# A change to a kernel

A Trainium2 kernel in Tile for eight cores. Each change is traced through the code before it is run; then its result is given, and at the end why.

## The inputs

From the reference program:

~~~python
D_MODEL = 1024
BATCH = 1
SEQ = 512
DEPTH = 1
CONV_WIDTH = D_MODEL
CONV_K = 3
RET_HEADS = 4
RET_QK_DIM = D_MODEL // RET_HEADS
RET_V_DIM = 2 * RET_QK_DIM
RET_QK = RET_HEADS * RET_QK_DIM
RET_V = RET_HEADS * RET_V_DIM
CHUNK = 128
ROPE_BASE = 10000.0
D_FF = -(-8 * D_MODEL // (3 * 256)) * 256
EPS = 1e-6
IN_SIZES = (CONV_WIDTH, CONV_WIDTH, CONV_WIDTH, RET_QK, RET_QK, RET_V, RET_V, D_MODEL, D_MODEL)
N_IN = sum(IN_SIZES)
kernel_name = "hybrid_shortconv_retention_gated_block"
_drawn_inputs = setup_float32
def setup_float32(seed: int = 0) -> dict:
    key = jax.random.key(0)
    ks = jax.random.split(key, 16)
    f32 = jnp.float32
    def normal(k, shape, scale):
        return jax.random.normal(k, shape, f32) * scale
    def gain(k, shape):
        return 1.0 + 0.05 * jax.random.normal(k, shape, f32)
    base_logit = jnp.log(2.0 ** (5.0 + jnp.arange(RET_HEADS, dtype=f32)) - 1.0)
    return {
        "x": jax.random.normal(ks[0], (BATCH, SEQ, D_MODEL), f32),
        "g_mix": gain(ks[1], (DEPTH, D_MODEL)),
        "w_in": normal(ks[2], (DEPTH, D_MODEL, N_IN), D_MODEL ** -0.5),
        "w_conv": normal(ks[3], (DEPTH, CONV_K, CONV_WIDTH), CONV_K ** -0.5),
        "dec_f": base_logit[None] + 0.01 * jax.random.normal(ks[4], (DEPTH, RET_HEADS), f32),
        "dec_b": base_logit[None] + 0.01 * jax.random.normal(ks[5], (DEPTH, RET_HEADS), f32),
        "g_ret": gain(ks[6], (DEPTH, RET_V)),
        "w_a_out": normal(ks[7], (DEPTH, CONV_WIDTH, D_MODEL), CONV_WIDTH ** -0.5),
        "w_r_out": normal(ks[8], (DEPTH, RET_V, D_MODEL), RET_V ** -0.5),
        "w_o": normal(ks[9], (DEPTH, D_MODEL, D_MODEL), D_MODEL ** -0.5),
        "g_ffn": gain(ks[10], (DEPTH, D_MODEL)),
        "w_ff_gate": normal(ks[11], (DEPTH, D_MODEL, D_FF), D_MODEL ** -0.5),
        "w_ff_up": normal(ks[12], (DEPTH, D_MODEL, D_FF), D_MODEL ** -0.5),
        "w_ff_down": normal(ks[13], (DEPTH, D_FF, D_MODEL), D_FF ** -0.5),
        "g_final": gain(ks[14], (D_MODEL,)),
    }
def setup_float32(seed=0):
    import zlib
    import numpy as np
    out = dict(_drawn_inputs(seed))
    spreads = {}
    factors = {'g_ret': 3.725}
    for name, (base, spread) in spreads.items():
        noise = np.random.default_rng([zlib.crc32(name.encode()), seed]).standard_normal(out[name].shape)
        drawn = base * np.exp(spread * noise) if base else spread * noise
        out[name] = __import__('jax').numpy.asarray(drawn.astype(out[name].dtype))
    for name, factor in factors.items():
        out[name] = (out[name] * factor).astype(out[name].dtype)
    return out
def setup_inputs():
    return {k: jnp.asarray(v).astype(jnp.bfloat16) for k, v in setup_float32(0).items()}
~~~

## The kernel

This version passes the check below.

~~~python
import numpy as np
import concourse.bass as bass
import concourse.tile as tile
from concourse import mybir
from concourse.libnrt import PhysicalAddress
from concourse.replica_groups import get_dma_mask_from_physical, logical_to_physical_core_id
BF = mybir.dt.bfloat16
F32 = mybir.dt.float32
ACT = mybir.ActivationFunctionType
OP = mybir.AluOpType
EPS = 1e-6
NWARM = 4
NSEM1, NSEM2 = 16, 17
GROUPS = [list(range(8))]
XC, GB, GC, Q0, K0, V0, GS, GA, GR = 0, 1024, 2048, 3072, 4096, 5120, 7168, 9216, 10240
def input_shard_spec():
    return {}
def _rope_tables():
    d = 256
    freqs = 10000.0 ** (-np.arange(0, d, 2, dtype=np.float32) / d)
    ang = np.arange(512, dtype=np.float32)[:, None] * freqs[None, :]
    cs = np.stack([np.cos(ang).T, np.sin(ang).T], axis=1)
    return np.stack([cs / 16, cs])
def kernel(tc, ins, outs):
    nc = tc.nc
    out = outs[0]
    w_in = ins["w_in"]
    import ml_dtypes
    rope_d = nc.inline_tensor(_rope_tables().astype(ml_dtypes.bfloat16), name="rope_tab")
    vpid = nc.vector.partition_id()
    with (
        tc.sbuf_pool(name="cp", bufs=1) as cp,
        tc.sbuf_pool(name="wk", bufs=2) as wk,
        tc.psum_pool(name="pmm", bufs=6) as pmm,
        tc.psum_pool(name="psm", bufs=2) as psm,
        tc.manual_schedule(),
    ):
        def sb(shape, dt, name):
            return cp.tile(shape, dt, name=name)
        def rsqrt(o, mean_square):
            nc.gpsimd.tensor_scalar(o, mean_square, EPS, None, op0=OP.add)
            nc.gpsimd.tensor_tensor(o, o, mhalf[:, 0 : o.shape[-1]], op=OP.pow)
        qk = sb([128, 2, 2, 2, 256], BF, "qk")
        v_own, v_par = sb([128, 4, 256], BF, "v_own"), sb([128, 4, 256], BF, "v_par")
        gs_par = sb([128, 2, 256], BF, "gs_par")
        a_all = [sb([128, 8, 128], BF, f"a_all{h}") for h in range(2)]
        r_all = [sb([128, 4, 256], BF, "r_all00"), sb([128, 4, 256], BF, "r_all01"), sb([128, 4, 512], BF, "r_all1")]
        m_all = [[sb([128, 4, 128], BF, f"m_all{h}{m}") for m in range(2)] for h in range(2)]
        x2_all = sb([128, 2, 4, 4, 128], BF, "x2_all")
        x2o = sb([128, 2, 2, 128], BF, "x2o")
        ss_all = [sb([128, 8, 1], F32, f"ss_all{h}") for h in range(2)]
        f_all = [[sb([128, 8, 256], BF, f"f_all{h}{f}") for f in range(2)] for h in range(2)]
        fs_all = sb([128, 8, 3, 128], BF, "fs_all")
        o_all = [sb([128, 8, 128], BF, f"o_all{i}") for i in range(4)]
        os_all = [sb([128, 8, 1], F32, f"os_all{i}") for i in range(4)]
        shared1 = [t[:] for t in [qk, v_par, gs_par, *a_all, *r_all, *m_all[0], *m_all[1], ss_all[0]]]
        shared1 += [x2_all[:, m, :, 0:3:2, :] for m in range(2)]
        shared2 = [t[:] for t in [x2o, ss_all[1], *f_all[0], *f_all[1], fs_all, *o_all, *os_all]]
        shared2 += [x2_all[:, m, :, 1:4:2, :] for m in range(2)]
        ld = nc.sync.dma_start
        ld2 = nc.scalar.dma_start
        dec = sb([128, 2, 4], BF, "dec")
        rows = sb([8, 128], BF, "rows")
        rows2 = sb([9, 128], BF, "rows2")
        x_sb = sb([128, 4, 1024], BF, "x_sb")
        xv = ins["x"][0, :, :].rearrange("(t p) c -> p t c", p=128)
        def wtile(name, n, k=8):
            return sb([128, k, n], BF, name)
        def wload(t, src):
            ld(out=t, in_=src.rearrange("(k p) c -> p k c", p=128))
        wqk, wv, wgs = wtile("wqk", 256), wtile("wv", 256), wtile("wgs", 256)
        wxc, wgc, wgb = (wtile(n, 128) for n in ("wxc", "wgc", "wgb"))
        wga, wgr, wa, wr, wo = wtile("wga", 256), wtile("wgr", 256), wtile("wa", 256), wtile("wr", 256, 16), wtile("wo", 256)
        xo = sb([128, 2, 256], BF, "xo")
        wg, wu = (wtile(n, 256) for n in ("wg", "wu"))
        wgs2, wus2 = (wtile(n, 384) for n in ("wgs2", "wus2"))
        wd = wtile("wd", 128, 22)
        rope = sb([128, 2, 512], BF, "rope")
        gfin = sb([128, 128], BF, "gfin")
        def xload(load, lo, hi, t0=0, t1=4):
            load(out=x_sb[:, t0:t1, lo:hi], in_=xv[:, t0:t1, lo:hi])
        dif = sb([128, 896], F32, "dif")
        dmid = dif[:, 384:512]
        def dif_part(lo, hi):
            nc.gpsimd.iota(
                dif[:, lo:hi],
                pattern=[[1, hi - lo]],
                base=lo - 384,
                channel_multiplier=-1,
                allow_small_or_imprecise_dtypes=True,
            )
        dif_part(384, 512)
        xload(ld, 0, 256, 0, 3)
        xload(ld2, 0, 256, 3, 4)
        nc.gpsimd.dma_start(out=rows[:], in_=ins["g_mix"][0, :].rearrange("(k p) -> k p", p=128))
        xload(ld2, 256, 512)
        xload(ld2, 512, 768)
        pid = nc.sync.partition_id()
        head = pid // 2
        par = pid % 2
        for i in range(2):
            wload(
                wqk[:, 4 * i : 4 * i + 4, :],
                w_in[0, i * 512 : i * 512 + 512, bass.ds(Q0 + head * 256 + par * 1024, 256)],
            )
            if i == 0:
                xload(ld, 768, 1024)
        wload(wv[:], w_in[0, :, bass.ds(V0 + pid * 256, 256)])
        ld(out=rope[:], in_=rope_d[bass.ds(par, 1), :, :, :].rearrange("o p a s -> (o p) a s"))
        wload(wxc[:], w_in[0, :, bass.ds(XC + pid * 128, 128)])
        wload(wgs[:], w_in[0, :, bass.ds(GS + pid * 256, 256)])
        wload(wgc[:], w_in[0, :, bass.ds(GC + pid * 128, 128)])
        ld(out=rows2[0:2, :], in_=ins["g_ffn"][0, bass.ds(head * 256, 256)].rearrange("(k p) -> k p", p=128))
        ld(out=rows2[2:5, :], in_=ins["w_conv"][0, :, bass.ds(pid * 128, 128)])
        ld(out=rows2[5:9, :], in_=ins["g_ret"][0, bass.ds(head * 512, 512)].rearrange("(k p) -> k p", p=128))
        def cols256(w):
            return w[0, :, bass.ds(head * 256, 256)]
        quad, quarter = pid // 4, pid % 4
        def ff_cols(n, at, width=256):
            return ins[n][0, :, bass.ds(at, width)]
        ff_own = quad * 1408 + quarter * 256
        ff_shared = quad * 1408 + 1024
        wz = sb([128, 512], BF, "wz")
        nc.vector.memset(wz[:], 0.0)
        def keep_warm(n):
            ps = psm.tile([128, 512], F32, name="sm")
            for _ in range(n):
                nc.tensor.matmul(ps[:], lhsT=wz[:, 0:128], rhs=wz[:], start=True, stop=True)
        keep_warm(NWARM)
        ones_b = sb([128, 128], BF, "ones_b")
        nc.vector.memset(ones_b[:], 1.0)
        onesf = sb([128, 128], F32, "onesf")
        nc.vector.memset(onesf[:], 1.0)
        mhalf = sb([128, 4], F32, "mhalf")
        nc.vector.memset(mhalf[:], -0.5)
        epsc = sb([128, 1], F32, "epsc")
        nc.vector.memset(epsc[:], EPS)
        dif_part(0, 384)
        dif_part(512, 896)
        nc.gpsimd.dma_start(out=dec[:, 0, :], in_=ins["dec_f"][0, :].partition_broadcast(128))
        nc.gpsimd.dma_start(out=dec[:, 1, :], in_=ins["dec_b"][0, :].partition_broadcast(128))
        identf = sb([128, 128], F32, "identf")
        nc.vector.tensor_scalar(identf[:], dmid, 0.0, None, op0=OP.is_equal)
        identt = sb([128, 128], BF, "identt")
        nc.vector.tensor_copy(identt[:], identf[:])
        ident = identt[:]
        ident2 = sb([128, 128], BF, "ident2")
        nc.vector.tensor_scalar(ident2[:], identf[:], 2.0, None, op0=OP.mult)
        lgt = sb([128, 2, 4], F32, "lgt")
        dummy = sb([128, 1], F32, "dummy")
        nc.scalar.activation(dummy[:], epsc[:], ACT.Softplus)
        dtab = sb([128, 896], BF, "dtab")
        lgh = sb([128, 3], F32, "lgh")
        dp = sb([128, 128], F32, "dp")
        dn_ = sb([128, 128], F32, "dn_")
        lgf, nb = lgh[:, 2:3], lgh[:, 1:2]
        sems, done_inc, sources = [], [0], []
        def open_collective(outs_, n):
            cm = tc.collective(replica_groups=GROUPS, shared_outs=outs_, sems=n)
            cc = cm.__enter__()
            sems[:] = list(cc.sems)
            done_inc[0] = 0
            sources.clear()
            return cm, cc, sems.pop(0)
        def close_collective():
            assert not sems, len(sems)
            cc.wait_inc(done, done_inc[0], acquire_for_writing=list(sources), block_collective=True)
            cm.__exit__(None, None, None)
        cm, cc, done = open_collective(shared1, NSEM1)
        def new_wait():
            return [sems.pop(0), 0, []]
        def settle(joint):
            cc.wait_inc(joint[0], joint[1], acquire=joint[2])
        def bcast(dst, src, repeat=None, rearrange=None, joint=None):
            s = joint[0] if joint else sems.pop(0)
            inc = cc.remote_dma_broadcast_einops(
                dst, src, remote_sem=s, repeat=repeat, rearrange=rearrange, local_sem=done
            )
            done_inc[0] += nc.gpsimd.remote_dma_broadcast_local_sem_inc
            sources.append(src)
            if joint:
                joint[1] += inc
                joint[2].append(dst)
            else:
                cc.wait_inc(s, inc, acquire=[dst])
        def to_partner(pick, acquire, joint=None):
            s = joint[0] if joint else sems.pop(0)
            n = 0
            for arm in tc.SwitchCoreId([mybir.EngineType.Pool], n=128):
                me = int(arm.logical) % 8
                phys = logical_to_physical_core_id(int(arm.logical) - me + (me ^ 1))
                pa = PhysicalAddress.from_phys(phys)
                mask = get_dma_mask_from_physical(arm.pa.phys, phys)
                n = bin(mask).count("1")
                dst, src = pick(me)
                cc.remote_dma(
                    dst, src, remote_sem=s, pid=pa.pnc, routing_id=arm.pa.rid, dma_engine_mask=mask, local_sem=done
                )
                sources.append(src)
            done_inc[0] += n
            if joint:
                joint[1] += n
                joint[2].extend(acquire)
            else:
                cc.wait_inc(s, n, acquire=acquire)
        def to_half(pick, acquire):
            s = sems.pop(0)
            for arm in tc.SwitchCoreId([mybir.EngineType.Pool], n=128):
                me = int(arm.logical) % 8
                peers = []
                for d in (2, 4, 6):
                    phys = logical_to_physical_core_id(int(arm.logical) - me + (me ^ d))
                    peers.append((get_dma_mask_from_physical(arm.pa.phys, phys), PhysicalAddress.from_phys(phys)))
                free, sends = 0xFFFF, []
                dst, src = pick(me)
                for mask, pa in sorted(peers, key=lambda m: bin(m[0]).count("1")):
                    own = [e for e in range(16) if (mask & free) >> e & 1]
                    own = sorted(own, key=lambda e: e // 4 % 2)[:4]
                    assert len(own) == 4
                    mask = sum(1 << e for e in own)
                    free &= ~mask
                    sends.append(
                        bass.RemoteDMATransfer(
                            src=bass.Src(src),
                            dst=bass.Dst(dst, rid=arm.pa.rid, pnc=pa.pnc, write_sem=s.sem),
                            dma_engine_mask=mask,
                        )
                    )
                cc.remote_dma_fused(sends, local_sem=done)
                sources.append(src)
            done_inc[0] += 12
            cc.wait_inc(s, 12, acquire=acquire)
        cols = sb([128, 17], F32, "cols")
        ptc = psm.tile([128, 8], BF, name="sm")
        hT = sb([128, 8, 512], BF, "hT")
        def transpose_t(k, pt, ts):
            for t in ts:
                nc.tensor.transpose(
                    pt[:, t * 128 : t * 128 + 128], x_sb[:, t, k * 128 : k * 128 + 128], ident
                )
        def scale_x(k, pt):
            if k % 2 == 0:
                nc.vector.tensor_scalar(hT[:, k, :], pt[:], cols[:, k : k + 1], None, op0=OP.mult)
            else:
                nc.scalar.activation(hT[:, k, :], pt[:], ACT.Copy, scale=cols[:, k : k + 1])
        def transpose_x(k):
            pt = pmm.tile([128, 512], BF, name="mm")
            transpose_t(k, pt, range(4))
            scale_x(k, pt)
        def proj_qk(j, i):
            for k in range(4 * i, 4 * i + 4):
                nc.tensor.matmul(
                    ps_qk[j][:],
                    lhsT=wqk[:, k, j * 128 : j * 128 + 128],
                    rhs=hT[:, k, :],
                    start=(k == 0),
                    stop=(k == 7),
                )
        pts = [pmm.tile([128, 512], BF, name="mm") for _ in range(2)]
        for k in range(2):
            transpose_t(k, pts[k], (0, 1, 2))
        transpose_t(0, pts[0], (3,))
        nc.tensor.transpose(ptc[:], rows[:], ident[0:8, 0:8])
        nc.vector.tensor_copy(cols[:, 0:8], ptc[:])
        scale_x(0, pts[0])
        transpose_t(1, pts[1], (3,))
        scale_x(1, pts[1])
        for k in range(2, 6):
            transpose_x(k)
        nc.scalar.activation(lgt[:], dec[:], ACT.Softplus, scale=-1.0)
        ps_qk = [pmm.tile([128, 512], F32, name="mm") for _ in range(2)]
        proj_qk(0, 0)
        for k in (6, 7):
            transpose_x(k)
        proj_qk(1, 0)
        proj_qk(0, 1)
        proj_qk(1, 1)
        def proj_T(w, between=None):
            ps = pmm.tile([128, 512], F32, name="mm")
            for k in range(8):
                if between is not None and k == between[0]:
                    between[1]()
                nc.tensor.matmul(ps[:], lhsT=w[:, k, :], rhs=hT[:, k, :], start=(k == 0), stop=(k == 7))
            return ps
        def proj_tok(w, t, o):
            for k in range(8):
                nc.tensor.matmul(
                    o,
                    lhsT=hT[:, k, t * 128 : t * 128 + 128],
                    rhs=w[:, k, :],
                    start=(k == 0),
                    stop=(k == 7),
                )
        nrm = sb([128, 2, 512], BF, "nrm")
        rn = sb([128, 2, 512], BF, "rn")
        junk = [t[:].rearrange("p i s -> p (i s)") for t in (nrm, rn)]
        msx = sb([128, 4], F32, "msx")
        rsx = sb([128, 4], F32, "rsx")
        rsx2 = sb([128, 4], F32, "rsx2")
        em = sb([128, 4], F32, "em")
        def sum_sq(t):
            if t % 2 == 0:
                nc.scalar.activation(
                    junk[0], x_sb[:, t, :], ACT.Square, scale=1.0 / 32, accum_out=msx[:, t : t + 1]
                )
            else:
                nc.vector.scalar_tensor_tensor(
                    junk[1],
                    x_sb[:, t, :],
                    1.0 / 1024,
                    x_sb[:, t, :],
                    op0=OP.mult,
                    op1=OP.mult,
                    accum_out=msx[:, t : t + 1],
                )
        nc.vector.tensor_copy(lgh[:, 0:2], lgt[:, :, bass.ds(vpid // 2, 1)].rearrange("p a o -> p (a o)"))
        nc.vector.tensor_scalar(lgh[:, 2:3], lgh[:, 0:1], -1.0, None, op0=OP.mult)
        nc.gpsimd.tensor_scalar(dp[:], dmid, 0.0, lgf, op0=OP.max, op1=OP.mult)
        nc.gpsimd.tensor_scalar(dn_[:], dmid, 0.0, nb, op0=OP.min, op1=OP.mult)
        nc.gpsimd.tensor_tensor(dp[:], dp[:], dn_[:], op=OP.add)
        for t in (0, 1, 3):
            sum_sq(t)
        raw = sb([128, 2, 512], BF, "raw")
        for j in range(2):
            nc.scalar.copy(raw[:, j, :], ps_qk[j][:])
        sum_sq(2)
        nc.scalar.activation(dummy[:], epsc[:], ACT.Exp)
        rsqrt(rsx[:], msx[:])
        pr = [[sb([128, 512], BF, f"pr{i}{j}") for j in range(2)] for i in range(2)]
        for i, j in ((0, 0), (1, 0), (1, 1), (0, 1)):
            nc.vector.tensor_tensor(pr[i][j][:], raw[:, j, :], rope[:, i, :], op=OP.mult)
        vpar = vpid % 2
        own = qk[:, bass.ds(vpar, 1), :, :, :].rearrange("p o h j s -> p (o h) j s")
        def halves(t):
            return t[:].rearrange("p (h s) -> p h s", h=2)
        nc.vector.tensor_tensor(own[:, :, 0, :], halves(pr[0][0]), halves(pr[1][1]), op=OP.subtract)
        nc.vector.tensor_tensor(own[:, :, 1, :], halves(pr[1][0]), halves(pr[0][1]), op=OP.add)
        nc.vector.tensor_copy(wgb[:, 0, 0:1], own[:, 0, 1, 0:1])
        to_partner(
            lambda me: (qk[:, 1, :, :, :], qk[:, 1, :, :, :])
            if me % 2
            else (qk[:, 0, 0, :, :], qk[:, 0, 1, :, :]),
            [qk[:]],
        )
        diag = sb([128, 4, 128], BF, "diag")
        for t in range(4):
            nc.vector.tensor_scalar(diag[:, t, :], ident, rsx[:, t : t + 1], None, op0=OP.mult)
        wload(wgb[:], w_in[0, :, bass.ds(GB + pid * 128, 128)])
        wload(wga[:], w_in[0, :, bass.ds(GA + head * 256, 256)])
        wload(wgr[:], w_in[0, :, bass.ds(GR + head * 256, 256)])
        wload(wa[:], cols256(ins["w_a_out"]))
        nc.vector.tensor_tensor(rsx2[:], rsx[:], rsx[:], op=OP.mult)
        nc.vector.tensor_scalar(em[:], msx[:], EPS, EPS, op0=OP.add, op1=OP.mult)
        for c in range(2):
            ps = pmm.tile([128, 2, 256], F32, name="mm")
            for i in range(2):
                proj_tok(wv, 2 * c + i, ps[:, i, :])
            for i in range(2):
                t = 2 * c + i
                nc.scalar.activation(v_own[:, t, :], ps[:, i, :], ACT.Copy, scale=rsx2[:, t : t + 1])
            if c == 0:
                nc.scalar.activation(dtab[:, 512:896], dif[:, 512:896], ACT.Exp, scale=lgf)
                nc.scalar.activation(dtab[:, 0:384], dif[:, 0:384], ACT.Exp, scale=nb)
                nc.scalar.activation(dtab[:, 384:512], dp[:], ACT.Exp)
        to_partner(lambda me: (v_par[:], v_own[:]), [v_par[:]])
        rb = sb([128, 512], BF, "rb")
        rb2 = sb([128, 512], F32, "rb2")
        def other_columns():
            prb = psm.tile([128, 512], F32, name="sm")
            nc.tensor.matmul(prb[:], lhsT=ones_b[:], rhs=diag[:].rearrange("p t c -> p (t c)"), start=True, stop=True)
            nc.scalar.activation(rb2[:], prb[:], ACT.Square)
            nc.scalar.copy(rb[:], prb[:])
            ptc = psm.tile([128, 10], BF, name="sm")
            nc.tensor.transpose(ptc[:, 0:9], rows2[:], ident[0:9, 0:9])
            nc.vector.tensor_copy(cols[:, 8:17], ptc[:, 0:9])
        ps_x = proj_T(wxc, between=(4, other_columns))
        hTo = wqk
        nc.vector.tensor_copy(hTo[:], hT[:, :, bass.ds(vpar * 256, 256)])
        rbo = sb([128, 256], BF, "rbo")
        nc.vector.tensor_copy(rbo[:], rb[:, bass.ds(vpar * 256, 256)])
        nc.vector.tensor_copy(xo[:], x_sb[:, bass.ds(vpar * 2, 2), bass.ds((vpid // 2) * 256, 256)])
        xcr = sb([128, 512], F32, "xcr")
        nc.vector.tensor_tensor(xcr[:], ps_x[:], rb2[:], op=OP.mult)
        nc.vector.tensor_copy(wr[:, 0, 0:1], xcr[:, 0:1])
        for i in range(2):
            wload(wr[:, 8 * i : 8 * i + 8, :], cols256(ins["w_r_out"])[i * 1024 : i * 1024 + 1024, :])
        sT = sb([128, 4, 256], BF, "sT")
        for g in range(2):
            ps = pmm.tile([128, 2, 256], F32, name="mm")
            for i in range(2):
                for j in range(2):
                    nc.tensor.matmul(
                        ps[:, i, :],
                        lhsT=qk[:, 1, g, j, i * 128 : i * 128 + 128],
                        rhs=qk[:, 0, 0, j, :],
                        start=(j == 0),
                        stop=(j == 1),
                    )
            for i in range(2):
                b = 2 * g + i
                nc.vector.tensor_tensor(
                    sT[:, b, :], ps[:, i, :], dtab[:, bass.ds(vpar * 256 + (384 - 128 * b), 256)], op=OP.mult
                )
        nc.vector.tensor_copy(wo[:, 0, 0:1], sT[:, 3, 0:1])
        wload(wo[:], cols256(ins["w_o"]))
        def pairs(t):
            return t[:].rearrange("p (c i s) -> p i c s", c=2, i=2)
        ps_c = proj_T(wgc)
        u = sb([128, 514], F32, "u")
        nc.vector.memset(u[:, 0:1], 0.0)
        nc.vector.memset(u[:, 513:514], 0.0)
        nc.vector.tensor_tensor(u[:, 1:513], ps_c[:], xcr[:], op=OP.mult)
        cv = sb([128, 512], F32, "cv")
        nc.scalar.activation(cv[:], u[:, 0:512], ACT.Copy, scale=cols[:, 10:11])
        nc.vector.scalar_tensor_tensor(cv[:], u[:, 1:513], cols[:, 11:12], cv[:], op0=OP.mult, op1=OP.add)
        nc.vector.scalar_tensor_tensor(cv[:], u[:, 2:514], cols[:, 12:13], cv[:], op0=OP.mult, op1=OP.add)
        nc.vector.tensor_tensor(cv[:], cv[:], rb[:], op=OP.mult)
        gs = sb([128, 4, 256], BF, "gs")
        for c in range(2):
            ps = pmm.tile([128, 2, 256], F32, name="mm")
            for i in range(2):
                proj_tok(wgs, 2 * c + i, ps[:, i, :])
            for i in range(2):
                t = 2 * c + i
                nc.scalar.activation(gs[:, t, :], ps[:, i, :], ACT.Silu, scale=rsx[:, t : t + 1])
        def partner_half(me):
            o = 2 * (1 - me % 2)
            return gs_par[:], gs[:, o : o + 2, :]
        to_partner(partner_half, [gs_par[:]])
        nc.vector.tensor_copy(wg[:, 0, 0:1], gs[:, 3, 0:1])
        wload(wg[:], ff_cols("w_ff_gate", ff_own))
        wload(wu[:], ff_cols("w_ff_up", ff_own))
        def wd_load(lo, hi):
            ld(
                out=wd[:, lo:hi, :],
                in_=ins["w_ff_down"][0, lo * 128 : hi * 128, bass.ds(pid * 128, 128)].rearrange(
                    "(n p) c -> p n c", p=128
                ),
            )
        wd_load(0, 5)
        st = sb([128, 2, 6], F32, "st")
        mv = sb([128, 2, 2], F32, "mv")
        rs = sb([128, 2], F32, "rs")
        nmr = sb([128, 2], F32, "nmr")
        rT = sb([128, 2, 4, 128], BF, "rT")
        gs_own = gs[:, bass.ds(vpar * 2, 2), :]
        em_own = em[:, bass.ds(vpar * 2, 2)]
        rets = []
        def retention(i):
            ret = pmm.tile([128, 512], F32, name="mm")
            for o, v in ((0, v_own), (256, v_par)):
                for b in range(4):
                    nc.tensor.matmul(
                        ret[:, o : o + 256],
                        lhsT=sT[:, b, i * 128 : i * 128 + 128],
                        rhs=v[:, b, :],
                        start=(b == 0),
                        stop=(b == 3),
                    )
            nc.vector.bn_stats(st[:, i, :], ret[:])
            nc.vector.bn_aggr(mv[:, i, :], st[:, i, :])
            nc.vector.tensor_tensor(rs[:, i : i + 1], mv[:, i, 1:2], em_own[:, i : i + 1], op=OP.add)
            nc.gpsimd.tensor_tensor(rs[:, i : i + 1], rs[:, i : i + 1], mhalf[:, 0:1], op=OP.pow)
            rets.append(ret)
        def ret_norm(i):
            nc.vector.scalar_tensor_tensor(
                nmr[:, i : i + 1], mv[:, i, 0:1], -1.0, rs[:, i : i + 1], op0=OP.mult, op1=OP.mult
            )
            nc.scalar.activation(
                nrm[:, i, :], rets[i][:], ACT.Identity, bias=nmr[:, i : i + 1], scale=rs[:, i : i + 1]
            )
        retention(0)
        ret_norm(0)
        retention(1)
        def ret_gate(i):
            for o, g in ((0, gs_own), (256, gs_par)):
                at = vpar * 256 if o == 0 else (1 - vpar) * 256
                nc.vector.tensor_tensor(
                    rn[:, i, bass.ds(at, 256)], nrm[:, i, o : o + 256], g[:, i, :], op=OP.mult
                )
        def ret_send(i):
            for g in range(2):
                pt = psm.tile([128, 2, 128], BF, name="sm")
                for e in range(2):
                    b = 2 * g + e
                    nc.tensor.transpose(pt[:, e, :], rn[:, i, b * 128 : b * 128 + 128], ident)
                for e in range(2):
                    b = 2 * g + e
                    if g == 0:
                        nc.scalar.activation(rT[:, i, b, :], pt[:, e, :], ACT.Copy, scale=cols[:, 13 + b : 14 + b])
                    else:
                        nc.vector.tensor_scalar(
                            rT[:, i, b, :], pt[:, e, :], cols[:, 13 + b : 14 + b], None, op0=OP.mult
                        )
            parts = ((r_all[0], 0, 2), (r_all[1], 2, 4)) if i == 0 else ((r_all[2], 0, 4),)
            def src(lo, hi):
                return rT[:, i, lo:hi, :].rearrange("p e s -> p (e s)")
            for r, lo, hi in parts:
                nc.vector.tensor_copy(r[:, bass.ds(vpid // 2, 1), :].rearrange("p o s -> p (o s)"), src(lo, hi))
            for r, lo, hi in parts:
                to_half(lambda me: (r[:, me // 2, :], src(lo, hi)), [r[:]])
        ret_gate(0)
        ret_norm(1)
        ps_b = proj_T(wgb)
        aT = sb([128, 2, 2, 128], BF, "aT")
        def conv_send(h):
            dup = wgs[:, 4 * h : 4 * h + 4, :]
            nc.vector.tensor_tensor(aT[:, h, :, :], pairs(ps_b)[:, h], pairs(cv)[:, h], op=OP.mult)
            nc.vector.tensor_copy(
                dup, aT[:, h, :, :].rearrange("p c s -> p (c s)").unsqueeze(1).to_broadcast([128, 4, 256])
            )
            bcast(
                a_all[h][:],
                dup.rearrange("p d (c s) -> p (d c) s", c=2),
                rearrange="R p S f -> S p R f"
            )
        ta = sb([128, 2, 2, 128], BF, "ta")
        tr = sb([128, 2, 2, 128], BF, "tr")
        def gate_mm(w, i):
            ps = pmm.tile([128, 2, 128], F32, name="mm")
            cs = slice(i * 128, i * 128 + 128)
            for m in range(2):
                for k in range(8):
                    nc.tensor.matmul(
                        ps[:, m, :],
                        lhsT=w[:, k, m * 128 : m * 128 + 128],
                        rhs=hTo[:, k, cs],
                        start=(k == 0),
                        stop=(k == 7),
                    )
            return ps
        def gate_act(o, i, ps):
            cs = slice(i * 128, i * 128 + 128)
            nc.vector.tensor_tensor(
                o[:, i, :, :], ps[:], rbo[:, cs].unsqueeze(1).to_broadcast([128, 2, 128]), op=OP.mult
            )
            nc.scalar.activation(o[:, i, :, :], o[:, i, :, :], ACT.Tanh, scale=0.5)
        def nat(c):
            return c // 2 + 2 * (c % 2)
        mT = sb([128, 2, 2, 128], BF, "mT")
        mas = [None, None]
        def y_a(i):
            ya = pmm.tile([128, 2, 128], F32, name="mm")
            for m in range(2):
                for k in range(8):
                    nc.tensor.matmul(
                        ya[:, m, :],
                        lhsT=wa[:, k, m * 128 : m * 128 + 128],
                        rhs=a_all[i][:, k, :],
                        start=(k == 0),
                        stop=(k == 7),
                    )
            mas[i] = wk.tile([128, 2, 128], F32, name="ma")
            nc.vector.scalar_tensor_tensor(mas[i][:], ta[:, i, :, :], 1.0, ya[:], op0=OP.add, op1=OP.mult)
        def y_r_mm(i, ms):
            yr = {m: pmm.tile([128, 128], F32, name="mm") for m in ms}
            for g in range(2):
                for m in ms:
                    for k in range(8):
                        d, b = k // 2, 2 * g + k % 2
                        r, at = (r_all[g], b - 2 * g) if i == 0 else (r_all[2], b)
                        nc.tensor.matmul(
                            yr[m][:],
                            lhsT=wr[:, 4 * d + b, m * 128 : m * 128 + 128],
                            rhs=r[:, d, at * 128 : at * 128 + 128],
                            start=(g == 0 and k == 0),
                            stop=(g == 1 and k == 7),
                        )
            return yr
        def y_r(i, m, after=None, yr=None):
            if yr is None:
                yr = y_r_mm(i, (m,))[m]
            mr = wk.tile([128, 128], F32, name="mr")
            nc.vector.scalar_tensor_tensor(mr[:], tr[:, i, m, :], 1.0, yr[:], op0=OP.add, op1=OP.mult)
            if after is not None:
                after(mr)
            nc.vector.tensor_tensor(mT[:, i, m, :], mas[i][:, m, :], mr[:], op=OP.add)
            nc.vector.tensor_copy(
                m_all[i][m][:, bass.ds(vpid // 2, 1), :].rearrange("p o s -> p (o s)"), mT[:, i, m, :]
            )
            to_half(lambda me: (m_all[i][m][:, me // 2, :], mT[:, i, m, :]), [m_all[i][m][:]])
        x2g = sb([128, 2, 2, 128], BF, "x2g")
        x2T = pr[1][0][:].rearrange("p (m i s) -> p m i s", i=2, m=2)
        sq = pr[0][1][:].rearrange("p (i m s) -> p i m s", i=2, m=2)
        ssp = sb([128, 2], F32, "ssp")
        gh = sb([128, 2], F32, "gh")
        nc.vector.tensor_scalar(gh[:], cols[:, 8:10], 0.5, None, op0=OP.mult)
        def w_out(i):
            pos = [pmm.tile([128, 128], F32, name="mm") for _ in range(2)]
            for g in range(2):
                for m in range(2):
                    ms = slice(m * 128, m * 128 + 128)
                    if g == 0:
                        nc.tensor.matmul(pos[m][:], lhsT=xo[:, i, ms], rhs=ident2[:], start=True, stop=False)
                    for k in range(4):
                        nc.tensor.matmul(
                            pos[m][:],
                            lhsT=wo[:, k * 2 + g, ms],
                            rhs=m_all[i][g][:, k, :],
                            start=False,
                            stop=(g == 1 and k == 3),
                        )
            for m in range(2):
                nc.vector.tensor_scalar(x2g[:, i, m, :], pos[m][:], gh[:, m : m + 1], None, op0=OP.mult)
                bcast(
                    x2_all[:, m].rearrange("p d n s -> p (d n) s")[:, i::2, :],
                    x2g[:, i, m, :],
                    repeat="R p f -> S p R f",
                )
                if i == 1 and m == 1:
                    nc.vector.tensor_copy(wus2[:, 4, 0:1], x2g[:, i, m, 0:1])
                    wload(wus2[:, 4:8, :], wus2_src[512:1024, :])
                nc.scalar.activation(sq[:, i, m, :], pos[m][:], ACT.Square, scale=0.5 / 32)
                nc.scalar.activation(x2T[:, m, i, :], pos[m][:], ACT.Copy, scale=0.5)
        def x2_stats(i):
            pss = psm.tile([128, 1], F32, name="sm")
            for m in range(2):
                nc.tensor.matmul(pss[:], lhsT=sq[:, i, m, :], rhs=ones_b[:, 0:1], start=(m == 0), stop=(m == 1))
            nc.vector.tensor_scalar(ssp[:, i : i + 1], pss[:], EPS / 4, None, op0=OP.add)
            bcast(ss_all[i][:], ssp[:, i : i + 1], repeat="R p f -> S p R f")
        def x2_partner(joint):
            nc.vector.tensor_copy(x2o[:, bass.ds(vpar, 1), :, :], x2T[:, bass.ds(vpar, 1), :, :])
            to_partner(lambda me: (x2o[:, me % 2, :, :], x2T[:, 1 - me % 2, :, :]), [x2o[:]], joint)
        conv_send(0)
        ga = gate_mm(wga, 0)
        ret_send(0)
        ret_gate(1)
        nc.vector.tensor_copy(wd[:, 5, 0:1], rn[:, 1, 0:1])
        wd_load(5, 8)
        gate_act(ta, 0, ga)
        conv_send(1)
        gr = gate_mm(wgr, 0)
        ga = gate_mm(wga, 1)
        ret_send(1)
        nc.vector.tensor_copy(wd[:, 8, 0:1], rn[:, 1, 0:1])
        wd_load(8, 13)
        gate_act(tr, 0, gr)
        gate_act(ta, 1, ga)
        y_a(0)
        yrs = y_r_mm(0, (0, 1))
        y_r(0, 0, yr=yrs[0])
        y_r(0, 1, yr=yrs[1], after=lambda mr: nc.vector.tensor_copy(wgs2[:, 0, 0:1], mr[:, 0:1]))
        wload(wgs2[:], ff_cols("w_ff_gate", ff_shared, 384))
        gate_act(tr, 1, gate_mm(wgr, 1))
        y_a(1)
        w_out(0)
        y_r(1, 0)
        x2_stats(0)
        y_r(1, 1, lambda mr: nc.vector.tensor_copy(wus2[:, 0, 0:1], mr[:, 0:1]))
        wus2_src = ff_cols("w_ff_up", ff_shared, 384)
        wload(wus2[:, 0:4, :], wus2_src[0:512, :])
        fT = wqk[:, 0:4, :].rearrange("p (f a) s -> p f (a s)", f=2)
        fsT = wqk[:, 4:6, :].rearrange("p a s -> p (a s)")[:, 0:384].rearrange("p (j s) -> p j s", j=3)
        rb4 = sb([128, 4, 128], F32, "rb4")
        dgs = [None, None]
        def x2_rms(h):
            s2 = wk.tile([128, 2], F32, name="s2")
            nc.vector.tensor_reduce(
                s2[:],
                ss_all[h][:].rearrange("p (d c) o -> p c (d o)", c=2),
                axis=mybir.AxisListType.X,
                op=OP.add,
            )
            nc.gpsimd.tensor_tensor(s2[:], s2[:], mhalf[:, 0:2], op=OP.pow)
            dg = wk.tile([128, 2, 128], BF, name="dg")
            for c in range(2):
                nc.vector.tensor_scalar(dg[:, c, :], ident, s2[:, c : c + 1], None, op0=OP.mult)
            dgs[h] = dg
        def x2_rms_bcast(h):
            prb = psm.tile([128, 256], F32, name="sm")
            nc.tensor.matmul(
                prb[:], lhsT=ones_b[:], rhs=dgs[h][:].rearrange("p c s -> p (c s)"), start=True, stop=True
            )
            pv = prb[:].rearrange("p (c s) -> p c s", c=2)
            nc.vector.tensor_copy(rb4[:, h : h + 3 : 2, :], pv)
        def gu_tile(h, w, f):
            ps = pmm.tile([128, 2, 128], F32, name="mm")
            for n in range(8):
                m, d = n // 4, n % 4
                nc.tensor.matmul(
                    ps[:],
                    lhsT=w[:, 2 * d + m, f * 128 : f * 128 + 128],
                    rhs=x2_all[:, m, d, h : h + 3 : 2, :],
                    start=(n == 0),
                    stop=(n == 7),
                )
            return ps
        x2c = wv[:, 0:4, :].rearrange("p a (b s) -> p (a b) s", b=2)
        chunk = vpid % 4
        def gu_shared(w, between=None):
            ps = pmm.tile([128, 3, 128], F32, name="mm")
            for j in range(3):
                if between is not None and j == 1:
                    between()
                for k in range(8):
                    nc.tensor.matmul(
                        ps[:, j, :],
                        lhsT=w[:, k, j * 128 : j * 128 + 128],
                        rhs=x2c[:, k // 2 + k % 2 * 4, :],
                        start=(k == 0),
                        stop=(k == 7),
                    )
            return ps
        def act(rb, pg, pu, o, between=None):
            n = pg.shape[1]
            g1 = wk.tile([128, 3, 128], F32, name="g1")
            nc.vector.tensor_tensor(g1[:, 0:n], pg[:], rb, op=OP.mult)
            g2 = wk.tile([128, 3, 128], BF, name="g2")
            nc.scalar.activation(g2[:, 0:n], g1[:, 0:n], ACT.Silu)
            if between is not None:
                between()
            u1 = wk.tile([128, 3, 128], BF, name="u1")
            nc.vector.tensor_tensor(u1[:, 0:n], pu[:], rb, op=OP.mult)
            nc.vector.tensor_tensor(o, u1[:, 0:n], g2[:, 0:n], op=OP.mult)
        def ff_own_act(h, f, pg, pu, between=None, send=True, joint=None):
            fo = fT[:, f, h * 256 : h * 256 + 256]
            act(rb4[:, h : h + 3 : 2, :], pg, pu, fo.rearrange("p (c s) -> p c s", c=2), between)
            if send:
                f_send(h, f, joint=joint)
        def f_send(h, f, lo=0, hi=256, joint=None):
            bcast(
                f_all[h][f][:, :, lo:hi],
                fT[:, f, h * 256 + lo : h * 256 + hi],
                repeat="R p f -> S p R f",
                joint=joint,
            )
        def ff_chunk():
            nc.vector.tensor_copy(
                x2c.unsqueeze(1), x2_all[:].rearrange("p m d n s -> p n (m d) s")[:, bass.ds(chunk, 1)]
            )
        def ff_shared_act(pg, pu):
            act(rb4[:, bass.ds(chunk, 1), :].to_broadcast([128, 3, 128]), pg, pu, fsT)
            bcast(
                fs_all[:].rearrange("p r j s -> p r (j s)"),
                fsT.rearrange("p j s -> p (j s)"),
                repeat="R p f -> S p R f",
            )
        p3s = [None, None]
        def down(h, t, f):
            if p3s[h] is None:
                p3s[h] = [pmm.tile([128, 128], F32, name="mm") for _ in range(2)]
            ts = slice(t * 128, t * 128 + 128)
            p3 = p3s[h][t]
            if f == 0:
                nc.tensor.matmul(p3[:], lhsT=x2o[:, t, h, :], rhs=ident, start=True, stop=False)
            tiles = []
            for r in range(8):
                if f < 2:
                    tiles.append((f_all[h][f][:, r, ts], 11 * (r // 4) + r % 4 * 2 + f))
                elif r < 6:
                    tiles.append((fs_all[:, r // 3 * 4 + h + 2 * t, r % 3, :], 11 * (r // 3) + 8 + r % 3))
            for e, (f_in, n) in enumerate(tiles):
                nc.tensor.matmul(p3[:], lhsT=f_in, rhs=wd[:, n, :], start=False, stop=(f == 2 - h and e == len(tiles) - 1))
        o3 = pr[0][0][:].rearrange("p (i s) -> p i s", i=4)
        o3s = sb([128, 4], F32, "o3s")
        def columns_out(i):
            p3 = p3s[i // 2][i % 2][:]
            jk = wk.tile([128, 128], BF, name="jk")
            nc.scalar.activation(jk[:], p3, ACT.Square, scale=1.0 / 32, accum_out=o3s[:, i : i + 1])
            bcast(os_all[i][:], o3s[:, i : i + 1], repeat="R p f -> S p R f")
            nc.vector.tensor_tensor(o3[:, i, :], p3, gfin[:], op=OP.mult)
            bcast(o_all[i][:], o3[:, i, :], repeat="R p f -> S p R f")
        r3 = sb([128, 4], F32, "r3")
        osb = hT[:].rearrange("p (i a) s -> p i (a s)", i=4)
        def rms(i):
            j8 = wk.tile([128, 8], F32, name="j8")
            nc.scalar.activation(j8[:], os_all[i][:, :, 0], ACT.Copy, accum_out=r3[:, i : i + 1])
            nc.scalar.activation(r3[:, i : i + 1], r3[:, i : i + 1], ACT.Sqrt, bias=epsc[:])
        def inv(i):
            nc.vector.reciprocal(r3[:, i : i + 1], r3[:, i : i + 1])
        def scale_rows(i, lo=0, hi=8, act=0):
            dst = osb[:, i, :].rearrange("p (r c) -> p r c", c=128)
            m = lo + act
            if act:
                nc.scalar.activation(dst[:, lo:m, :], o_all[i][:, lo:m, :], ACT.Copy, scale=r3[:, i : i + 1])
            if m < hi:
                nc.vector.tensor_scalar(dst[:, m:hi, :], o_all[i][:, m:hi, :], r3[:, i : i + 1], None, op0=OP.mult)
            (nc.scalar if m == hi else nc.sync).dma_start(
                out=out[0, nat(i) * 128 : nat(i) * 128 + 128, lo * 128 : hi * 128], in_=osb[:, i, lo * 128 : hi * 128]
            )
        x2_rms(0)
        close_collective()
        cm, cc, done = open_collective(shared2, NSEM2)
        p0 = gu_tile(0, wg, 0), gu_tile(0, wu, 0)
        w_out(1)
        x2_rms_bcast(0)
        p1 = []
        def first_half():
            p1.append(gu_tile(0, wg, 1))
            x2_stats(1)
        joint = new_wait()
        ff_own_act(0, 0, *p0, first_half, joint=joint)
        p1.append(gu_tile(0, wu, 1))
        ff_own_act(0, 1, *p1, ff_chunk, joint=joint)
        x2_partner(joint)
        settle(joint)
        nc.vector.tensor_copy(wd[:, 13, 0:1], fT[:, 1, 0:1])
        wd_load(13, 22)
        ld(out=gfin[:], in_=ins["g_final"][bass.ds(pid * 128, 128)].partition_broadcast(128))
        x2_rms(1)
        p0 = [gu_tile(1, wg, 0)]
        ps = gu_shared(wgs2), gu_shared(wus2, lambda: x2_rms_bcast(1))
        ff_shared_act(*ps)
        p0.append(gu_tile(1, wu, 0))
        ff_own_act(1, 0, *p0)
        ff_own_act(1, 1, gu_tile(1, wg, 1), gu_tile(1, wu, 1), send=False)
        nc.scalar.activation(dummy[:], epsc[:], ACT.Sqrt)
        for f in range(3):
            down(0, 0, f)
        columns_out(0)
        for t in range(2):
            f_send(1, 1, t * 128, t * 128 + 128)
        rms(0)
        for f in range(3):
            down(0, 1, f)
        columns_out(1)
        inv(0)
        scale_rows(0)
        for t, f in ((0, 0), (0, 2), (1, 0), (0, 1)):
            down(1, t, f)
        rms(1)
        columns_out(2)
        inv(1)
        scale_rows(1)
        for f in (2, 1):
            down(1, 1, f)
        columns_out(3)
        rms(2)
        rms(3)
        inv(2)
        scale_rows(2)
        inv(3)
        scale_rows(3, 0, 5)
        scale_rows(3, 5, 8, act=3)
        close_collective()
~~~

## The check

Each version is built for the chip and then run in the instruction-level simulator with its race detector on. The run must end, and the outputs must be finite and agree with the reference within bounds. A version can fail by a data race, a semaphore race, a deadlock, NaN or inf, wrong values, a read of memory that it has not written, or a refusal by the build. The simulator fills memory that was never written with NaN and refuses most reads of bytes that still belong to an earlier tile. Tile gives a tile its slot at its first write; tiles of one tag take their slots in the order in which the code first writes them, while other ready work may be reordered; a deadlock over slots is found when the kernel is built.

## Change 1, to the kernel above

~~~diff
--- before.py
+++ after.py
@@ -736,6 +736,7 @@
                 repeat="R p f -> S p R f",
             )
         p3s = [None, None]
+        last_mm = [None] * 4
         def down(h, t, f):
             if p3s[h] is None:
                 p3s[h] = [pmm.tile([128, 128], F32, name="mm") for _ in range(2)]
@@ -750,15 +751,22 @@
                 elif r < 6:
                     tiles.append((fs_all[:, r // 3 * 4 + h + 2 * t, r % 3, :], 11 * (r // 3) + 8 + r % 3))
             for e, (f_in, n) in enumerate(tiles):
-                nc.tensor.matmul(p3[:], lhsT=f_in, rhs=wd[:, n, :], start=False, stop=(f == 2 - h and e == len(tiles) - 1))
+                last_mm[2 * h + t] = nc.tensor.matmul(p3[:], lhsT=f_in, rhs=wd[:, n, :], start=False, stop=(f == 2 - h and e == len(tiles) - 1))
         o3 = pr[0][0][:].rearrange("p (i s) -> p i s", i=4)
         o3s = sb([128, 4], F32, "o3s")
         def columns_out(i):
             p3 = p3s[i // 2][i % 2][:]
             jk = wk.tile([128, 128], BF, name="jk")
-            nc.scalar.activation(jk[:], p3, ACT.Square, scale=1.0 / 32, accum_out=o3s[:, i : i + 1])
+            scaled = nc.vector.tensor_tensor(o3[:, i, :], p3, gfin[:], op=OP.mult)
+            squares = nc.scalar.activation(jk[:], p3, ACT.Square, scale=1.0 / 32, accum_out=o3s[:, i : i + 1])
+            tc.declare_no_dep(squares.ins, scaled.ins, reason="two reads of one PSUM tile")
+            tc.add_manual_dep(
+                squares.ins,
+                last_mm[i].ins.name,
+                mybir.DependencyInfo(mybir.DependencyClass.Sync, mybir.DependencyReason.DATA),
+                reason="the sums are complete",
+            )
             bcast(os_all[i][:], o3s[:, i : i + 1], repeat="R p f -> S p R f")
-            nc.vector.tensor_tensor(o3[:, i, :], p3, gfin[:], op=OP.mult)
             bcast(o_all[i][:], o3[:, i, :], repeat="R p f -> S p R f")
         r3 = sb([128, 4], F32, "r3")
         osb = hT[:].rearrange("p (i a) s -> p i (a s)", i=4)
@@ -832,4 +840,7 @@
         inv(3)
         scale_rows(3, 0, 5)
         scale_rows(3, 5, 8, act=3)
+        held = sb([128, 4], F32, "held")
+        for i in range(4):
+            nc.vector.tensor_copy(held[:, i : i + 1], p3s[i // 2][i % 2][:, 0:1])
         close_collective()
~~~

### Trace

**Step 1. The hunks.**
- Hunk 1: a Python list `last_mm = [None] * 4`, no device memory.
- Hunk 2: `down` stores each accumulating matmul in `last_mm[2 * h + t]`. The operands are unchanged.
- Hunk 3: in `columns_out`, VectorE's multiply (`p3`, `gfin` to `o3[:, i, :]`) moves ahead of ScalarE's Square (`p3` to `jk`, `o3s`). `tc.declare_no_dep(squares.ins, scaled.ins, ...)` drops one edge, and `tc.add_manual_dep` adds one from the Square to `last_mm[i]`. The PSUM tag is `mm`, 6 slots.
- Hunk 4: new SBUF tile `held` [128, 4] F32, and four VectorE copies of column 0 of each `p3s` tile before `close_collective()`.

**Step 2. Indices of `last_mm`.** Does entry i name the last matmul of the right tile? `columns_out(i)` uses `p3s[i // 2][i % 2]`, and the stored index is 2h + t.
- i = 0: `down(0, 0, f)` for f = 0, 1, 2 writes entry 0. The f = 2 call has 6 tiles, and its sixth carries `stop` because f == 2 - 0.
- i = 1: `down(0, 1, f)` ends likewise, in entry 1.
- i = 2: the calls are (0,0), (0,2), (1,0), (0,1). Entry 2 is last set by f = 1, the eighth tile, where f == 2 - 1 gives `stop`. The (1,0) call writes entry 3 only.
- i = 3: `for f in (2, 1)` ends with f = 1 in entry 3.

Each entry is the group's final matmul when it is read. The matmul that adds `x2o` under f == 0 is not recorded, but it comes first in its group. The Trainium skill's TensorE page says matmuls complete in program order, so the stored one bounds the whole group.

**Step 3. Direction of the added edge.** The call has the form `add_manual_dep(from_inst, to_inst.name, ...)`, and the from instruction is the one that waits. Here the Square waits on the matmul with class `Sync`, across TensorE and ScalarE. The matmul is issued earlier, so no cycle arises. The Square therefore cannot read a partial sum even if its direct wait had been folded into the dropped edge.

**Step 4. Space and slots for `held`.** The tile needs 16 bytes per partition, padded to 32. Is there room?
- Shared buffers, `qk` through `os_all`: 65,728.
- `dec`, `rows`, `rows2`, `x_sb`: 8,736, giving 74,464.
- Weights, `xo`, `rope`, `gfin`: 72,448, giving 146,912.
- The remaining `cp` tiles, from `dif` (3,584) through `r3`: 52,416, giving 199,328.
- `wk`, 5,440 times 2 bufs: 10,880, giving 210,208.

With `held` it is 210,240, against about 212,992 usable, so it fits.

For PSUM, the four copies keep all four `p3s` tiles alive to the end. After `p3s[0]` takes two `mm` slots, only `p3s[1]` takes two more, four of six. No later `mm` tile is created, so no slot wait can close a cycle.

**Step 5. Legality and bytes of the moved and new operands.** `scaled` has one PSUM input, one SBUF input and an SBUF output, all on VectorE. The copies read [128, 1] fp32 from PSUM into fp32 SBUF, which VectorE may do. `gfin` is loaded by `ld(out=gfin[:], ...)` well before the first `columns_out`, and the move changes nothing about its write. `o3` is `pr[0][0]`, last read by the rope subtraction. Every column of `held` is written before the kernel ends, and none is read. The values are the same products and sums as before.

**Step 6. Semaphores and the two broadcasts.** The order is still `os_all[i]` and then `o_all[i]`, each taking one entry of `sems`. The count of 17 is unchanged, since the hunk adds no `bcast`. Both sources are now written before the first broadcast is traced, and each broadcast still has its own producer ahead of it.

**Step 7. What orders the two reads of `p3`?** For i = 0, `scaled` reads [128, 128] fp32 of `p3s[0][0]` on VectorE, and `squares` reads exactly the same bytes on ScalarE. PSUM tiles are padded to a bank, so this is one bank across all four quadrants.

In the earlier text no declaration touched the pair. Tile's bank tracker serializes any two engines on one bank of one tensor, reads included, so the multiply waited for the Square.

Now the line `tc.declare_no_dep(squares.ins, scaled.ins, reason="two reads of one PSUM tile")` withdraws exactly that edge. Is there another path?
- The matmul edge makes both reads wait for the same event. It orders neither after the other.
- The outputs are disjoint: `o3[:, i, :]` on one side, `jk` and `o3s` on the other. No data passes between them.
- The broadcasts follow each producer and gate neither read.
- `held` comes on VectorE after `scaled`, far later, and cannot place `squares` relative to `scaled`.
- ScalarE and VectorE have separate queues, so trace order and `manual_schedule` give no cross-engine order.

Nothing closes the gap.

**Step 8. Does read against read matter?** The stated reason assumes that two reads are harmless. The Trainium skill's PSUM page says otherwise: ScalarE-read with VectorE-read on one bank × quadrant raises `PSUM_COLLISION`, and colliding readers mostly get wrong data. Both instructions are released by the same final matmul and each lasts hundreds of nanoseconds. For i = 0 VectorE's preceding work, the `ff_own_act` products, precedes 22 tile matmuls plus the `x2o` one, so it is likely idle. Overlap is the expected case. The same pattern repeats for i = 1, 2, 3.

**Step 9. Would `held` cover it?** It extends the lifetime of the banks, so a release cannot overtake the Square. That addresses reuse of a slot and leaves simultaneous access as it is.

**Step 10. Forecast.** Indices, space, slots, semaphores and values all close. The first fault met is at `columns_out(0)`: two engines on one PSUM bank with their ordering edge withdrawn, a bank conflict on any schedule that lets both start at the matmul's completion. The remaining doubt is whether the race detector counts two reads, since the printed lines do not show its rule. The forecast is a data race of the PSUM bank kind.

Verdict before the run: it fails with a data race (chance of passing: 24 in 100).

### Result

The version failed with a data race.

~~~text
concourse.bass_interp.WorkerRaceCondition: Worker process crashed during simulation: 1 (exit code 1), 4 (exit code 1), 5 (exit code 1), 6 (exit code 1), 8 (exit code 1)
Worker 1 raised bass_rust.PsumBankConflict: PSUM bank conflict (core 0): DVE READ(mm_2469) and the earlier Activation READ(mm_2469) both use PSUM bank 5, partitions 0-31, and nothing orders them: the earlier instruction is Activation instruction #53 and engine DVE is only synchronized with Activation instructions through #51. Two engines may not access one 2048-byte PSUM bank within the same 32-partition quadrant at the same time, reads included and whether or not their bytes overlap (here partitions 0-127 on Activation and 0-127 on DVE): the bank is one single-ported RAM per partition and the [cut]
Prior Instruction I-2496 : ACT Activation wait:S[PE_88]>=512 out=[dt.bfloat16@jk_2494_set:[[128, 128], [1, 128]], dt.float32@o3s_2109_set:[[4, 128], [1, 1]]] in=[dt.float32@mm_2469_set:[[128, 128], [1, 128]], 0, 0.03125, 0] func=ActivationFunctionType.Square  update:S[Activation_88]++1 layer=timed_kernel
Current Instruction I-2495 : DVE TensorTensor wait:S[PE_88]>=512 out=[dt.bfloat16@pr00_311_set:[[512, 128], [1, 128]]] in=[dt.float32@mm_2469_set:[[128, 128], [1, 128]], dt.bfloat16@gfin_162_set:[[128, 128], [1, 128]]] op=AluOpType.mult  update:S[DVE_88]++1 layer=timed_kernel
Prior Instruction Traceback:
File "kernel.py", line 818, in kernel
columns_out(0)
File "kernel.py", line 761, in columns_out
squares = nc.scalar.activation(jk[:], p3, ACT.Square, scale=1.0 / 32, accum_out=o3s[:, i : i + 
~~~

## Trying a fix

Step 7 found it: `tc.declare_no_dep` left I-2495 (DVE) and I-2496 (Activation #53) only `S[PE_88]>=512`. DVE, synchronized through #51, meets that read on bank 5. Removing that line restores the edge for all four columns and keeps the multiply first.

~~~diff
--- before.py
+++ after.py
@@ -760,5 +760,4 @@
             scaled = nc.vector.tensor_tensor(o3[:, i, :], p3, gfin[:], op=OP.mult)
             squares = nc.scalar.activation(jk[:], p3, ACT.Square, scale=1.0 / 32, accum_out=o3s[:, i : i + 1])
-            tc.declare_no_dep(squares.ins, scaled.ins, reason="two reads of one PSUM tile")
             tc.add_manual_dep(
                 squares.ins,
~~~

Without the declaration, Tile makes each Square wait for the multiply traced before it on the same bank. The `held` copies follow both reads and get their own ordering. VectorE's earlier work before each multiply needs only earlier broadcasts, so no cycle appears; 17 semaphores and 210,240 bytes stay as they were. The remaining risk is a fault around the manual edge or the late copies that the first message hid. Chance of passing: 91 in 100.

The patched version passed the check.

The run confirms that restoring Tile's edge clears the conflict, with the multiply still first (the patched version was not run on a chip). It cures the fault and gives up the simultaneous reads of `p3`. The manual edge and `held` stay, neither tested alone. The forecast's "needs only earlier broadcasts" is false: VectorE's earlier work also waits for matmuls, loads and ScalarE results, such as `rms(0)` before `inv(0)`.

## Why change 1 failed

Rule: two engines may not access one PSUM bank in the same quadrant at once, reads included. The message states it, and so does the skill's PSUM page. Before the change, Tile's ordering of a same-bank pair protected these lines.

A chip would be harmed when the reads overlap: the page reports `PSUM_COLLISION`, with colliding readers mostly getting wrong data (this version on a chip: not run).

The trace in hindsight. Step 7 decided it, and step 8 supplied the rule that reads count. Step 2's entries of `last_mm` and step 4's total of 210,240 bytes hold when recounted.

Step 1 numbers four hunks where the printed diff has three: the changes to `down` and `columns_out` share the second. Nothing else rests on that count.

The failing run settles step 10's open doubt, whether the detector counts two reads, and confirms `columns_out(0)` as the place. Step 3's direction of the manual edge was read from argument names. The message shows the Square waiting on PE, which fits it. The patched version keeps that edge and `held` and passes, so neither was the fault.

To carry over. When a change uses `declare_no_dep` on two instructions of different engines that touch one PSUM tile in a common 32-partition quadrant, look for another path ordering them: a shared wait on the producing matmul orders neither after the other, and two reads can still collide.
